# A change to a kernel

A Trainium2 kernel in raw Bass. Each change is traced through the code before it is run; then its result is given, and at the end why.

## The inputs

From the reference program:

~~~python
D_MODEL = 2048
BATCH = 1
SEQ = 256
DEPTH = 1
DEC_BATCH = 8
DEC_SEQ = 1
PAST_LEN = 2048
PAGE_SIZE = 128
NSA_HEADS = 16
NSA_KV_HEADS = 2
NSA_GROUP = NSA_HEADS // NSA_KV_HEADS
NSA_DH = 64
CMP_BLOCK = 32
CMP_STRIDE = 16
CMP_SPAN = CMP_BLOCK // CMP_STRIDE
CMP_HIDDEN = 64
SEL_BLOCK = 64
SEL_TOPK = 16
SEL_FORCE = 1.0e6
NSA_WINDOW = 512
DIL_PAIRS = ((128, 1), (512, 4), (2048, 16))
DIL_GROUPS = len(DIL_PAIRS)
DIL_HPG = 4
DIL_HEADS = DIL_GROUPS * DIL_HPG
DIL_DH = 128
ROPE_THETA = 500000.0
ROPE_FRACTION = 4
RMS_EPS = 1e-6
D_FF = ((8 * D_MODEL + 3 * 256 - 1) // (3 * 256)) * 256
Q_BLOCK = 128
NEG_INF = -1e30
NSA_Q_W = NSA_HEADS * NSA_DH
NSA_KV_W = 3 * 2 * NSA_KV_HEADS * NSA_DH
NSA_GATE_W = 3 * NSA_HEADS
DIL_QKV_W = 3 * DIL_HEADS * DIL_DH
MERGE_W = 2 * D_MODEL
PROJ_W = NSA_Q_W + NSA_KV_W + NSA_GATE_W + DIL_QKV_W + MERGE_W
DIL_OUT_W = DIL_HPG * DIL_DH
kernel_name = 'adaln_nsa_dilated_parallel_decoder_step'
~~~

The reference program's inputs, by name, type and shape:

~~~text
x_prompt: float32 [1, 256, 2048]
x_sample: float32 [8, 1, 2048]
cache_cmp_kv: float32 [1, 160, 128, 2, 2, 64]
cache_sel_kv: float32 [1, 160, 128, 2, 2, 64]
cache_win_kv: float32 [1, 8, 512, 2, 2, 64]
cache_dil1_kv: float32 [1, 8, 128, 2, 4, 128]
cache_dil2_kv: float32 [1, 8, 512, 2, 4, 128]
cache_dil3_kv: float32 [1, 8, 2048, 2, 4, 128]
page_table: int32 [8, 16]
c_prompt: float32 [1, 2048]
c_sample: float32 [8, 2048]
w_ada: float32 [1, 2048, 12288]
b_ada: float32 [1, 12288]
norm1_g: float32 [1, 2048]
w_in: float32 [1, 2048, 10544]
cmp_w1: float32 [1, 2, 32, 64, 64]
cmp_w2: float32 [1, 2, 64, 64]
cmp_pe: float32 [1, 2, 32, 64]
w_br_nsa: float32 [1, 1024, 2048]
w_br_dil: float32 [1, 512, 2048]
w_out: float32 [1, 2048, 2048]
norm2_g: float32 [1, 2048]
w_gate: float32 [1, 2048, 5632]
w_up: float32 [1, 2048, 5632]
w_down: float32 [1, 5632, 2048]
normf_g: float32 [2048]
~~~

## The kernel

This version passes the check below. Parts that the changes do not touch are left out, as marked.

~~~python
from contextlib import ExitStack
import numpy as np
import concourse.bass as bass
import concourse.mybir as mybir
from concourse.alu_op_type import AluOpType as ALU
F32 = mybir.dt.float32
F32R = mybir.dt.float32r
I32 = mybir.dt.int32
U32 = mybir.dt.uint32
ACT = mybir.ActivationFunctionType
AX = mybir.AxisListType
P = 128
# ... lines 13 to 118 left out
class Signal:
    def __init__(self, sem, seen):
        self.sem, self.seen, self.marks, self.n = sem, seen, {}, 0
    def mark(self, *key, by=1):
        self.n += by
        if key:
            assert key not in self.marks, key
            self.marks[key] = self.n
        return self.sem, by
    def at(self, *key):
        if self.seen is None:
            return self.sem, 1
        return self.sem, self.seen[key]
# ... lines 132 to 149 left out
def program(nc, i_, o_, ctx, seen):
# ... lines 151 to 158 left out
    mem = ctx.enter_context(nc.sbuf_tensor("mem", [P, WORDS], F32))
# ... lines 160 to 165 left out
    def part(words, at=None):
# ... lines 167 to 169 left out
        assert a + words <= WORDS, (a + words, WORDS)
# ... lines 171 to 211 left out
    assert top[0] == CMP0 + 2 * 16 * 64
# ... lines 213 to 215 left out
    assert top[0] == CMP0 + CMP_W
# ... lines 217 to 226 left out
    cbsh = mem[:, ctop:ctop + 508]
    chid = mem[:, ctop + 508:ctop + 1016]
    cgl = mem[:, ctop + 1016:ctop + 1524]
    kTcP = mem[:, tmV0:tmV0 + 512].rearrange("p (j n) -> p j n", j=4)
    pbsh, phid, pgl = (mem[:, tmV0 + 512 + 64 * n:tmV0 + 576 + 64 * n].rearrange("p (j n) -> p j n", j=4) for n in range(3))
    pgv = mem[:, tmV0 + 704:tmV0 + 704 + 4 * NBP]
    cmp_p = tmN[:, :, 0:2, :].rearrange("p q j f -> p q (j f)")[:, :, 0:H * NBP].rearrange("p q (x n) -> p q x n", n=NBP)
    cmp_stat = small[:, 40:72].rearrange("p (q x) -> p q x", q=QT)
    cos_at = CONST["cos_nsa"][0]
    cmp_pt = mem[:, cos_at:cos_at + 8 * P].rearrange("p (q f) -> p q f", q=QT)
    class Zone:
        def __init__(self, a, words):
            self.a, self.end = a, a + words
        def take(self, words):
            a = self.a
            self.a += words
            assert self.a <= self.end, (self.a, self.end)
            return a
    def at(a, words):
        return mem[:, a:a + words]
    z_qk, z_dqk = Zone(qk0, (G + 3) * T), Zone(dqk0, 2 * DHEADS * T)
    z_tmn, z_tmv = Zone(dqk0 + 2 * DHEADS * T, QT * 6 * P), Zone(tmV0, QT * DHEADS * P)
    z_tmp, z_const, z_at = Zone(rstd0 + T, 4 * T), Zone(CONST_A, CONST["rowsel"][0] - CONST_A), Zone(at0, 2 * EW + 4 * P)
    slot3 = z_dqk.take(4096)
    c_sample = at(z_tmv.take(CONST["before"][0] - CONST_P), CONST["before"][0] - CONST_P)
    qb = at(z_tmv.take(B * 32), B * 32).rearrange("p (b r) -> p b r", r=32)
    qz = at(z_tmv.take(DHEADS * 64), DHEADS * 64).rearrange("p (j x) -> p j x", x=64)
    dqnew = at(z_tmv.take(96), 96).rearrange("p (j b) -> p j b", b=B)
    dknew = at(z_tmv.take(96), 96).rearrange("p (j b) -> p j b", b=B)
    knew = at(z_tmv.take(16), 16).rearrange("p (j b) -> p j b", b=B)
    pcmp, ptc = at(z_tmv.take(P), P), at(z_tmv.take(P), P)
    imp = at(z_tmv.take(4 * NSEL), 4 * NSEL)
    ranks = at(z_tmv.take(4 * NSEL), 4 * NSEL).rearrange("p (j i) -> p j i", i=NSEL)
    selx = at(z_tmv.take(P), P).rearrange("p (c j) -> p c j", c=4)
    am = at(z_tmv.take(P), P).rearrange("p (c j) -> p c j", c=4)
    gx = at(z_tmv.take(192), 192)
    gate12 = at(z_tmv.take(12), 12).rearrange("p (c r) -> p c r", r=3)
    stat_m, stat_d = (at(z_tmv.take(8), 8).rearrange("p (c r) -> p c r", r=2) for n in range(2))
    stat_n = at(z_tmv.take(2), 2)
    dstat = at(z_tmv.take(8), 8)
    st_m, st_w = (at(z_tmv.take(32), 32) for n in range(2))
    first = z_dqk.a
    before_c, rk = at(z_dqk.take(NSEL * NSEL), NSEL * NSEL), at(z_dqk.take(NSEL * NSEL), NSEL * NSEL).rearrange("p (j i) -> p j i", i=NSEL)
    z_dqk2 = Zone(first, z_dqk.end - first)
    win_at = [z_dqk2.take(1024), z_qk.take(1024), z_qk.take(1024)]
    win = [at(a, 1024).rearrange("p (t f) -> p t f", t=4) for a in win_at]
    SW = 656
    S = [at(z_qk.take(SW), SW), at(z_const.take(SW), SW)]
    PTW = 4 * P + P + 2 * P
    PTs = [at(z_const.take(PTW), PTW) for n in range(2)]
    Sw = at(z_at.take(256), 256).rearrange("p (c u r h) -> p c u r h", c=4, u=2, r=2)
    oR = at(z_at.take(2048), 2048).rearrange("p (c u r f) -> p c u r f", c=4, u=2, r=2)
    st_e = at(z_const.take(P), P)
    KSB = [z_tmp.take(512) for n in range(2)] + [z_tmn.take(512) for n in range(3)] + [z_dqk2.take(512) for n in range(2)]
    kcS, vcS = (at(CMP0 + n * B * P, B * P).rearrange("p (b n) -> p b n", n=P) for n in range(2))
    Ed, PTd = S[0][:, 0:408], PTs[0][:, 0:6 * P]
    oRd = [at(KSB[2], 1024).rearrange("p (b f) -> p b f", f=P), at(KSB[0], P)]
    USES = 16
    def g_slot(w):
        return slot3 if w % 4 == 0 else ring0 + (w % 4 - 1) * SLOT
    def page(b):
        return at(g_slot(b), SLOT).rearrange("p (t f) -> p t f", f=CW)
    def dil_rows(kv, b, g):
        a = g_slot(8 + 4 * kv + b // 2) + b % 2 * 1536 + g * 512
        return at(a, 512)
    def key_buffer(y):
        return at(KSB[y % 7], 512)
    prod = mem[:, region + KT * T:region + (KT + 4) * T].rearrange("p (j t) -> p j t", t=T)
    xs8 = gT[:, 0:B].unsqueeze(1)
    mT = mem[:, region:region + KT * T].rearrange("p (j t) -> p j t", t=T)
    fT = mem[:, region:region + FT * T].rearrange("p (j t) -> p j t", t=T)
    fourth = region + FT * T
    assert fourth + SLOT <= WORDS
    spare = fourth + SLOT
    dead_consts = CONST["cos_nsa"][0]
    def tiles_at(*runs):
        return [a + j * T for a, n in runs for j in range(n)]
    ffn_high = [spare, spare + 2048, spare + 4096 + 4 * T, dead_consts]
    h_high = tiles_at((oN0, 12), (spare + 4096, 4))
    siluP = part(KT * 32).rearrange("p (k c) -> p k c", c=32)
# ... lines 307 to 313 stand in the diff
    def ada_banks(part_):
        return (bank[3], bank[1]) if part_ < ADA_FIRST else (bank[6], bank[7])
    merge_high, wout_high = ffn_high[0:3], ffn_high[3:] + ffn_high[0:3]
    x_high = tiles_at((region + (KT + 4) * T, 24), (spare + 4096, 4))
    x_low = tiles_at((hT0, KT), (oN0, 12))
    m_low = tiles_at((region, KT))
    KD = FT // 4
    down_high = [spare, spare + KD * P, dead_consts, dead_consts + KD * P]
    F_EARLY = 6
    f_high = tiles_at((spare + 2 * KD * P, 4), (ffn_high[2] + 2048, 2), (hT0, 16), (oN0, 12), (spare + 2 * KD * P + 4 * T, 10))
    assert f_high[3] + T <= ffn_high[1] + 2048 <= h_high[12] and f_high[-1] + T <= f_high[4] and f_high[5] + T <= WORDS
    assert dead_consts + 2 * KD * P <= CONST_P + 96
    def half_chunk(a, k, f=0, n=P):
        return piece(a, k * n, F32R)[:, :].rearrange("p (k n) -> p k n", n=n)[:, :, f * P:(f + 1) * P]
    def half_tile(a):
        return piece(a, T, F32R)[:, :]
    def slot_at(s):
        return ring0 + s * SLOT if s < 3 else fourth
    c_rows = mem[:, region:region + D]
    c_sig = facA.rearrange("p j c -> p (j c)")
    x_tm = mem[:, region + 2 * D:region + 4 * D].rearrange("p (q f) -> p q f", q=QT)
    x_ts = mem[:, region + 4 * D:region + 5 * D]
    vec_rows = mem[:, region + 5 * D:region + 5 * D + 2 * P].rearrange("p (u f) -> p u f", u=2)
    assert region + 5 * D + 512 <= fourth
    ada_row = tmp.rearrange("p j t -> p (j t)")[:, 0:512]
    y_tm, y_ts = x_tm, x_ts
    KS0 = mem[:, fourth:fourth + 4096]
    first_pages = [mem[:, a:a + 4096] for a in (hT0, region, region + 4096)]
    def first_page(b):
        return first_pages[0 if b == 0 else 1 + (b - 1) % 2]
    kv_new = mem[:, spare:spare + 2 * B * P]
    kcS0, vcS0 = (kv_new[:, n * B * P:(n + 1) * B * P].rearrange("p (b n) -> p b n", n=P) for n in range(2))
    kv_kept = nc.dram_tensor("kv_kept", (P, 2 * B * P), F32, kind="Internal").ap()
    pages = ctx.enter_context(nc.sbuf_tensor("pages", [P, B], I32))
    runs = ctx.enter_context(nc.sbuf_tensor("runs", [P, B], U32))
    bank = [ctx.enter_context(nc.psum_tensor(f"bank{n}", [P, 512], F32)) for n in range(8)]
    const_loaded = sem("const_loaded")
    pe_, act_, dve_ = signal("pe_step"), signal("act_step"), signal("dve_step")
    outs_stored = signal("outs_stored")
    stage_stored = [signal(f"stage{s}_stored") for s in range(2)]
    cmp_stored, rows_stored = signal("cmp_stored"), signal("rows_stored")
    sample_const, order_loaded = sem("sample_const"), sem("order_of_blocks_loaded")
    slot_in = [signal(f"sample_slot{s}_in") for s in range(4)]
    slot_pages = [signal(f"sample_slot{s}_pages_in") for s in range(4)]
    const_rest, c_loaded, x_loaded, vec_loaded = sem("const_rest"), sem("c_loaded"), sem("x_loaded"), sem("vec_loaded")
    pages_loaded = sem("pages_loaded")
    cmp_loaded = sem("compression_weights_loaded")
    kv_stored, kv_loaded = sem("compressed_kv_stored"), sem("compressed_kv_loaded")
    proj_in = [signal(f"projection_weights{s}_in") for s in range(4)]
    pages_in = [signal(f"pages{s}_in") for s in range(3)]
    win_in = [signal(f"window{s}_in") for s in range(3)]
    caches_copied = signal("caches_copied")
    ada_in = [signal(f"ada_weights{s}_in") for s in range(4)]
    mg_high, mg_low, mg_half = sem("merge_high_parts"), sem("merge_low_parts"), sem("merge_halves_used")
    mg_sig, mg_kept = sem("merge_sigmoids"), sem("merge_kept")
    mg_t = sem("merge_products")
    wo_high, wo_low, wo_half = sem("wout_high_parts"), sem("wout_low_parts"), sem("wout_halves_used")
    wo_t, wo_kept = sem("wout_products"), sem("wout_kept")
    ff_silu, ff_kept = sem("ffn_silu"), sem("ffn_kept")
    ff_high, ff_low, ff_half = sem("ffn_high_parts"), sem("ffn_low_parts"), sem("ffn_halves_used")
    nf_sq, nf_sum, nf_total = sem("last_norm_squares"), sem("last_norm_summed"), sem("last_norm_total")
    dn_high, dn_low, dn_half = sem("down_high_parts"), sem("down_low_parts"), sem("down_halves_used")
    dn_t, dn_kept = sem("down_products"), sem("down_kept")
    w_ld = {ph: [sem(f"{ph}_loaded{s}") for s in range(4)] for ph in ("merge", "wout", "ffn", "down")}
    w_ada, w_in, w_out = i_["w_ada"][0], i_["w_in"][0], i_["w_out"][0]
    w_gate, w_up, w_down = i_["w_gate"][0], i_["w_up"][0], i_["w_down"][0]
    w_bn, w_bd = i_["w_br_nsa"][0], i_["w_br_dil"][0]
    def rows(w, c, n=CW):
        return w[:, c].rearrange("(k p) n -> p k n", p=P)
    def head_rows(kv, c):
        return w_bn[kv * G * DH:(kv + 1) * G * DH, c].rearrange("(k d) n -> d k n", d=DH)
    CHUNKS = [(C_GATE, 48)] + [(C_KV + P * j, P) for j in range(6)] + [(P * j, P) for j in range(8)] \
        + [(C_DIL + P * j, P) for j in range(3 * DHEADS)]
    TILES = [("gate", 0)] + [(("k", "v")[j % 2], j // 2) for j in range(6)] + [("q", j) for j in range(8)] \
        + [(k, h) for k in ("dq", "dk", "dv") for h in range(DHEADS)]
    NT = len(TILES)
    def chunk_low(n):
        return ring0 + n % 4 * 2048
    def chunk_high(n):
        return ring0 + (4 + n % 2) * 2048
    def chunk_piece(a, n, dtype):
# ... lines 395 to 401 stand in the diff
    TURNED = ("k", "v", "dk", "dv")
    def made(n):
        return dve_.at("roped", n) if TILES[n][0] in ROPED else act_.at("raw", n)
    LASTN = NT - 1
    UNITS = [("d", qt, h) for h in range(HG) for qt in range(QT)] + [("n", qt, g) for g in range(G) for qt in range(QT)]
# ... lines 407 to 416 stand in the diff
        if kind == "n":
            return [((2 * kv + br) * W + kb * P, tmN[:, kb, 2 * (br + 1) + 1, kv * DH:(kv + 1) * DH])
                    for kv in range(KVH) for br in range(2) for kb in range(qt + 1)]
        return [(g * W + kb * P, tmV[:, kb, g * HG + h, :]) for g in range(NG) for kb in range(qt + 1)]
    block = ctx.enter_context(nc.Block())
    @block.sync
    def _(sp):
        sp.dma_start(c_rows[0:1, :], i_["c_prompt"]).then_inc(c_loaded, 16)
        sp.dma_start(c_rows[1:1 + B, :], i_["c_sample"]).then_inc(c_loaded, 16)
        sp.dma_start(c_all[:, 0:CONST_A], i_["const"][:, 0:CONST_A]).then_inc(const_loaded, 16)
        sp.dma_start(x_tm, i_["x_prompt"][0].rearrange("(q p) f -> p q f", p=P)).then_inc(x_loaded, 16)
        sp.dma_start(x_ts[0:B, :], i_["x_sample"].rearrange("b o f -> (b o) f")).then_inc(x_loaded, 16)
        def ada_load(a):
            part_, step = a // ADA_STEPS, a % ADA_STEPS
            sp.dma_start(slot(ada_slot(a), ADA_K, D),
                         w_ada[step * ADA_K * P:(step + 1) * ADA_K * P, part_ * D:(part_ + 1) * D].rearrange("(k p) n -> p k n", p=P))\
                .then_inc(*ada_in[ada_slot(a)].mark("w", a, by=16))
        for a in range(NA1):
            if a == 3:
                sp.dma_start(c_all[:, CONST_A:CONST_P], i_["const"][:, CONST_A:CONST_P]).then_inc(const_rest, 16)
            if a >= 3:
                sp.wait_ge(*pe_.at("ada", a - 3))
# ... lines 439 to 445 stand in the diff
            if c == 20:
                sp.wait_ge(kv_stored, 16)
                sp.wait_ge(*pe_.at("hid", "p"))
                sp.dma_start(kcS.rearrange("p b n -> p (b n)"), kv_kept[:, 0:B * P]).then_inc(kv_loaded, 16)
                sp.dma_start(vcS.rearrange("p b f -> p (b f)"), kv_kept[:, B * P:2 * B * P]).then_inc(kv_loaded, 16)
        for a in range(NA1, NA1 + 3):
            sp.wait_ge(*pe_.at("acc", NT - 2 if a == NA1 else NT - 1))
            ada_load(a)
# ... lines 454 to 460 stand in the diff
                sp.dma_start(before_c, i_["const"][:, before_at:CONST_W]).then_inc(order_loaded, 16)
        for b in range(B):
            sp.wait_ge(*(dve_.at("am") if b == 0 else pe_.at("s", NU - 1) if b < 3 else pe_.at("win_used", b - 3)))
            sp.dma_start(win[b % 3], i_["cache_win_kv"][0, b].rearrange("(p t) s h d -> p t (s h d)", t=4))\
                .then_inc(*win_in[b % 3].mark("use", b, by=16))
        for w in range(B, USES):
            kv, q = (w - 8) // 4, w % 4
            sp.wait_ge(*pe_.at("used", w - 4))
            for b in (2 * q, 2 * q + 1):
                for g, (_, d) in enumerate(DIL):
                    src = i_[f"cache_dil{g + 1}_kv"][0, b].rearrange("(n r) s h d -> n r s (h d)", r=d)[:, 0, kv]
                    sp.dma_start(dil_rows(kv, b, g), src)\
                        .then_inc(*slot_in[w % 4].mark(*(("use", w) if (b % 2, g) == (1, NG - 1) else ()), by=16))
        def merge_load(s, col):
            if s < 2:
                sp.dma_start(slot(s), rows(w_in, bass.ds(col, CW))).then_inc(w_ld["merge"][s], 16)
            else:
                for kv in range(KVH):
                    sp.dma_start(slot(2)[kv * DH:(kv + 1) * DH, 0:8, :], head_rows(kv, slice(0, CW))).then_inc(w_ld["merge"][2], 16)
                sp.dma_start(slot(2)[:, 8:12, :], rows(w_bd, slice(0, CW))).then_inc(w_ld["merge"][2], 16)
        for s in range(3):
            sp.wait_ge(*pe_.at("used", 13 + s))
            merge_load(s, (C_MERGE, C_MERGE + D, 0)[s])
        with sp.Fori(1, 8) as i:
            cols = [sp.snap(i * CW + C_MERGE), sp.snap(i * CW + (C_MERGE + D))]
            sp.wait_ge(mg_half, i * 6 - 4)
            merge_load(0, cols[0])
            sp.wait_ge(mg_half, i * 6 - 2)
            merge_load(1, cols[1])
        for i in range(2):
            for s in range(4):
                if i == 0:
                    if s < 3:
                        sp.wait_ge(mg_half, 44 + 2 * s)
                else:
                    sp.wait_ge(wo_half, 2 * s + 2)
                sp.dma_start(slot(s), rows(w_out, slice((4 * i + s) * CW, (4 * i + s + 1) * CW))).then_inc(w_ld["wout"][s], 16)
        for s in range(4):
            sp.wait_ge(wo_half, 10 + 2 * s)
            sp.dma_start(slot(s), rows((w_gate, w_up)[s % 2], bass.ds((s // 2) * CW, CW))).then_inc(w_ld["ffn"][s], 16)
        with sp.Fori(1, 11) as i:
            cols = [sp.snap(i * (2 * CW)), sp.snap(i * (2 * CW) + CW)]
            for s in range(4):
                sp.wait_ge(ff_half, i * 8 + (2 * s - 6))
                sp.dma_start(slot(s), rows((w_gate, w_up)[s % 2], bass.ds(cols[s // 2], CW)))\
                    .then_inc(w_ld["ffn"][s], 16)
        def down_load(s, col):
            sp.dma_start(slot(s, KD), w_down[s * KD * P:(s + 1) * KD * P, col].rearrange("(k p) n -> p k n", p=P))\
                .then_inc(w_ld["down"][s], 16)
        for s in range(4):
            sp.wait_ge(ff_half, 80 + 2 * s + 2)
            down_load(s, bass.ds(0, CW))
        with sp.Fori(1, 8) as i:
            col = sp.snap(i * CW)
            for s in range(4):
                sp.wait_ge(dn_half, i * 8 + (2 * s - 6))
                down_load(s, bass.ds(col, CW))
        for k in range(0, KT, 4):
            sp.wait_ge(*act_.at("y", k + 2))
            sp.wait_ge(*dve_.at("y", k + 3))
            cols = slice(k * P, (k + 4) * P)
            sp.dma_start(o_["y_prompt"][0].rearrange("(q p) f -> p q f", p=P)[:, :, cols], y_tm[:, :, cols])\
                .then_inc(*outs_stored.mark(by=16))
        sp.dma_start(o_["y_sample"].rearrange("b o f -> (b o) f"), y_ts[0:B, :]).then_inc(*outs_stored.mark("y", by=16))
        sp.wait_ge(*outs_stored.at("y"))
        sp.wait_ge(*caches_copied.at("all"))
        for s in range(2):
            sp.wait_ge(*stage_stored[s].at("last"))
        sp.wait_ge(*rows_stored.at("all"))
    @block.gpsimd
    def _(pool):
        def first_gathers():
            for u in range(B):
                if u:
                    pool.wait_ge(*pe_.at(*{1: ("siluT",), 2: ("xT", KT - 1)}.get(u, ("used0", u - 2))))
                src = i_["cache_cmp_kv"][0].rearrange("n (j t) s h d -> (n j) (t s h d)", j=8)
                pool.indirect_dma_start(first_page(u), None, src, bass.IndirectOffsetOnAxis(runs[:, u:u + 1], 0))\
                    .then_inc(*pages_in[u % 3].mark("use", u, by=16))
        def selected_gathers():
            for w in range(B):
                if w == 0:
                    pool.wait_ge(*dve_.at("sample_q"))
                elif w < 4:
                    pool.wait_ge(*pe_.at("ada", NA - 4 + w))
# ... lines 545 to 558 left out
        for c in range(B // 2):
            for eighth, (z, a) in enumerate(copies("dil3", 2048, c, 8)):
                pool.wait_ge(*pe_.at("acc", 3 + (8 * c + eighth) * (NT - 4) // 32))
# ... lines 562 to 577 left out
    def _(pe):
# ... lines 579 to 609 left out
        def ada(a):
            part_, step = a // ADA_STEPS, a % ADA_STEPS
            if step == 0 and part_ not in (0, ADA_FIRST):
                pe.wait_ge(*act_.at("ada_row", part_ - 1))
            pe.wait_ge(*ada_in[ada_slot(a)].at("w", a))
            for k in range(ADA_K):
                for j in range(4):
                    last = mm(ada_banks(part_)[0][32 * j:32 * j + 32, :], siluP[:, step * ADA_K + k, :],
                              slot(ada_slot(a), ADA_K, D)[:, k, j * 512:(j + 1) * 512],
                              start=(step == k == 0), stop=(step == ADA_STEPS - 1 and k == ADA_K - 1))
            last.then_inc(*pe_.mark("ada", a))
        def ada_turn(part_):
            pe.wait_ge(*act_.at("ada_row", part_))
            if part_ not in (0, ADA_FIRST):
# ... lines 624 to 664 left out
        for x in range(NX + 2):
            if x < NA1:
                ada(x)
            sample_compress(x)
            if x and x % ADA_STEPS == 0 and x <= NA1:
                ada_turn(x // ADA_STEPS - 1)
# ... lines 671 to 691 left out
        for n in range(NT + 2):
# ... lines 693 to 712 left out
            if n < NT:
# ... lines 714 to 728 left out
                last.then_inc(*pe_.mark("acc", n))
# ... lines 730 to 741 left out
            if 1 <= n <= NT:
# ... lines 743 to 746 left out
        pe.wait_ge(*dve_.at("roped", NT - DHEADS - 1))
# ... lines 748 to 805 left out
        for u in range(NU + 2):
            if u < NU:
# ... lines 808 to 811 left out
            for a, at_unit in UNIT_OF_STEP.items():
                if at_unit == u:
                    ada(a)
# ... lines 815 to 818 left out
            if 1 <= u <= NU:
# ... lines 820 to 822 left out
            if u in TURN_AT:
                if TURN_AT[u] == ADA_FIRST + 1:
                    pe.wait_ge(*dve_.at("am"))
                    pe.wait_ge(*act_.at("cpt"))
                ada_turn(TURN_AT[u])
            if u == 14:
# ... lines 829 to 831 left out
                pe.wait_ge(*dve_.at("mod", ADA_FIRST))
# ... lines 833 to 891 left out
        def pair_values(c):
# ... lines 893 to 896 left out
            for b in (2 * c, 2 * c + 1):
                for r in range(2):
                    z = (b % 2 * 2 + r) * P
                    probs_ = PTs[c % 2][:, r * 4 * P:(4 - 3 * r) * P + r * 4 * P]
                    for t in range(4 if r == 0 else 1):
                        for g in range(4):
                            values = page(b)[:, 4 * g + t, P:2 * P] if r == 0 else win[b % 3][:, g, P:2 * P]
                            mm(bank[7][32 * g:32 * g + 32, z:z + P], probs_[:, t * P + 32 * g:t * P + 32 * g + 32], values,
# ... lines 905 to 938 left out
        pe.wait_ge(*act_.at("o", NU - 1))
        pe.wait_ge(*dve_.at("max", NU - 1))
# ... lines 941 to 1068 left out
        def ffn(i, first):
            for s in range(4):
                if first and s == 0:
                    pe.wait_ge(ff_low, 2)
                    both_halves(0)
                    continue
                if not first:
                    if s % 2:
                        pe.wait_ge(ff_kept, i * 4 + (s - 3))
                    else:
                        pe.wait_ge(ff_silu, i * 4 + (s - 2))
                for f in range(2):
                    pe.wait_ge(ff_low, i * 8 + (2 * s + f + 1))
                    split_products(bank[2 * s + f][:, 0:T], slot_at(s), ffn_high[(2 * s + f) % 4], f, KT, h_high, h_low,
                                   True, True).then_inc(ff_half, 1)
        ffn(0, True)
        with pe.Fori(1, 11) as i:
            ffn(i, False)
        def down(i, u, first, very_first=False):
            if not first:
                pe.wait_ge(dn_kept, i * 4 + (2 * u - 2))
            for s in range(4):
                for f in range(2):
                    pe.wait_ge(dn_low, i * 16 + (8 * u + 2 * s + f + 1))
                    split_products(bank[2 * u + f][:, 0:T], slot_at(s), down_high[(2 * s + f) % 4], f, KD,
                                   f_high[s * KD:(s + 1) * KD], f_low[s * KD:(s + 1) * KD], s == 0, s == 3,
                                   f"f_low{s}" if very_first and f == 0 else None).then_inc(dn_half, 1)
        pe.wait_ge(ff_silu, 42)
        down(0, 0, True, True)
        pe.wait_ge(ff_kept, 42)
        down(0, 1, True)
        with pe.Fori(1, 4) as i:
            down(i, 0, False)
            down(i, 1, False)
        pe.wait_ge(nf_sum, 16)
        mm(bank[7][:, 0:T], ones, rstd, start=True, stop=True).then_inc(nf_total, 1)
        for k in range(KT):
            pe.wait_ge(*dve_.at("yT", k))
            if k >= 8:
                pe.wait_ge(*(dve_ if k % 2 else act_).at("y", k - 8))
            z = bank[k % 8]
            for q in range(QT):
                turn(z[:, q * P:(q + 1) * P], hT[:, k, q * P:(q + 1) * P], ident)
            turn(z[0:B, TP:TP + P], hT[:, k, TP:T], ident).then_inc(*pe_.mark("y", k))
    def norm_tiles(x):
        k = 2 * (x - 2 * ADA_STEPS - 3)
        return range(k, k + 2) if 0 <= k < KT else ()
    PARTS = [(h, l) for h in range(2) for l in range(2)]
    def pair_columns(x, half, h, l):
        sh, m = 2 * (x % 4 // 2) + h, 4 * (x % 2) + 2 * half
        return KS0[l * DH:(l + 1) * DH, sh * 1024 + m * P:sh * 1024 + (m + 2) * P].rearrange("p (m n) -> p m n", n=P)
    def turned_tokens(x, half, h, l):
        return bank[4 + 2 * (x % 2) + half][h * DH:(h + 1) * DH, :].rearrange("p (m l n) -> p m l n", m=2, l=2)[:, :, l, :]
    @block.scalar
    def _(act):
        A, cp = nc.scalar.activation, nc.scalar.copy
        act.dma_start(pages[:], i_["pages"]).then_inc(pages_loaded, 16)
        act.dma_start(vec_rows[0:96, 0, :], i_["b_ada"][0].rearrange("(j f) -> j f", f=P)).then_inc(vec_loaded, 16)
        for n, v in enumerate((i_["norm1_g"][0], i_["norm2_g"][0], i_["normf_g"])):
            act.dma_start(vec_rows[KT * n:KT * (n + 1), 1, :], v.rearrange("(j f) -> j f", f=P)).then_inc(vec_loaded, 16)
        act.dma_start(cmp_all, i_["cmp_all"]).then_inc(cmp_loaded, 16)
        act.wait_ge(*pe_.at("siluT"))
        A(c_sig, bank[0][:, 0:KT * 9], ACT.Sigmoid).then_inc(*act_.mark("sig"))
        for k in range(KT + 1):
            if k < KT and k % 2 == 0:
                act.wait_ge(*pe_.at("xT", k))
                cp(xT[:, k, :], bank[2 + k % 4][:, 0:T]).then_inc(*act_.mark("xT", k))
            if k >= 1:
                act.wait_ge(*(act_ if k % 2 else dve_).at("xT", k - 1))
                if k >= 5:
                    act.wait_ge(*dve_.at("sq", k - 5))
                A(tmp[:, (k - 1) % 4, :], xT[:, k - 1, :], ACT.Square).then_inc(*act_.mark("sq", k - 1))
        def ada_out(part_):
            act.wait_ge(*pe_.at("ada", (part_ + 1) * ADA_STEPS - 1))
            if part_ >= 1:
                act.wait_ge(*pe_.at("ada_turn", part_ - 1))
            cp(ada_row, ada_banks(part_)[0][:, :]).then_inc(*act_.mark("ada_row", part_))
        act.wait_ge(*dve_.at("ms", "n1"))
        A(rstd, rstd, ACT.Sqrt).then_inc(*act_.mark("root", "n1"))
        act.wait_ge(*pe_.at("pe"))
# ... lines 1149 to 1155 stand in the diff
            cp(chunk_piece(chunk_high(n), n, F32R), chunk_piece(chunk_low(n), n, F32)).then_inc(*act_.mark("w_high", n))
        NX = 4 * B
        for x in range(NX + 3):
            if x and x % ADA_STEPS == 0 and x <= NA1:
                ada_out(x // ADA_STEPS - 1)
            for k in norm_tiles(x):
                act.wait_ge(*dve_.at("hs", "n1", k))
                A(hT[:, k, 0:TP], hT[:, k, 0:TP], ACT.Identity, bias=modT[:, k, 0:1]).then_inc(*act_.mark("h", "n1", k))
            if x < NX:
                act.wait_ge(*pe_.at("cx", x, 0))
                for h, l in PARTS:
                    cp(pair_columns(x, 0, h, l), turned_tokens(x, 0, h, l)).then_inc(*act_.mark(*(("cx", x) if (h, l) == (1, 1) else ())))
            for k in norm_tiles(x):
                act.wait_ge(*act_.at("h", "n1", k))
                cp(half_tile(n1_high[k]), hT[:, k, :]).then_inc(*act_.mark("n1_high", k))
            if x in (NX - 3, NX - 2):
                weights_high(x - NX + 3)
            if x >= 4 and x % 4 == 0:
                b = x // 4 - 1
                act.wait_ge(*pe_.at("hid", b))
                cp(cbsh[0:64].rearrange("p (j n) -> p j n", j=4)[:, :, 0:NBS],
                   bank[0][64:128, :].rearrange("p (j n) -> p j n", j=4)[:, :, 1:NBS + 1]).then_inc(*act_.mark("bsh", b))
                act.wait_ge(*dve_.at("hid", b))
                A(cgl[0:64].rearrange("p (j n) -> p j n", j=4)[:, :, 0:NBS],
                  chid[0:64].rearrange("p (j n) -> p j n", j=4)[:, :, 0:NBS], ACT.Gelu_apprx_tanh).then_inc(*act_.mark("gelu", b))
            if x >= 5 and x % 4 == 1:
                b = x // 4 - 1
                act.wait_ge(*pe_.at("kvc", b))
                cp(kcS0[:, b, 0:NBS], bank[2][:, 0:NBS]).then_inc(*act_.mark())
                cp(vcS0[0:NBS, b, :], bank[2][0:NBS, P:2 * P]).then_inc(*act_.mark("kvc", b))
        act.wait_ge(*act_.at("kvc", B - 1))
        act.dma_start(kv_kept, kv_new).then_inc(kv_stored, 16)
        def norm(tag, gate):
            if tag != "n1":
                act.wait_ge(*dve_.at("ms", tag))
                A(rstd, rstd, ACT.Sqrt).then_inc(*act_.mark("root", tag))
            if gate is None:
                return
            for k in range(KT):
                act.wait_ge(*dve_.at("hs", tag, k))
                A(hT[:, k, 0:TP], hT[:, k, 0:TP], ACT.Identity, bias=modT[:, gate * KT + k, 0:1])\
                    .then_inc(*act_.mark(*(("h", tag) if k == KT - 1 else ("h", tag, k))))
        tiles = dict(enumerate(TILES))
        stores = [0, 0]
        def tm(n):
            kind, j = TILES[n]
            if kind not in TURNED:
                return
            act.wait_ge(*pe_.at("tm", n))
            z = bank[6 + n % 2]
            zq = z[:, 0:TP].rearrange("p (q f) -> p q f", q=QT)
            if kind in "kv":
                dst, row = tmN[:, :, 2 * j + (kind == "v"), :], 2 * j + (kind == "v")
            elif kind == "dv":
                dst, row = tmV[:, :, j, :], 6 + DHEADS + j
            else:
                u = (j // 2) % 2
                if j >= 4 and j % 2 == 0:
                    act.wait_ge(*stage_stored[u].last())
                dst, row = stage[:, u, :, (j % 2) * P:(j % 2 + 1) * P], 6 + j
            cp(dst, zq).then_inc(*act_.mark())
            cp(tmS[0:B, row, :], z[0:B, TP:TP + P]).then_inc(*act_.mark("tm", n))
            if kind == "dk" and j % 2:
                u, g, hh = (j // 2) % 2, j // HG, (j % HG) - 1
                act.wait_ge(*act_.last())
                o = o_[f"p_dil{g + 1}"][0, 0]
                if g == 0:
                    act.dma_start(o[:, 0, hh:hh + 2, :].rearrange("t h d -> t (h d)"), stage[:, u, 1, :])\
                        .then_inc(*stage_stored[u].mark(by=16))
                else:
                    act.dma_start(o[:, 0, hh:hh + 2, :].rearrange("(q p) h d -> p q (h d)", p=P), stage[:, u, :, :])\
                        .then_inc(*stage_stored[u].mark(*(("last",) if j >= DHEADS - 4 else ()), by=16))
            if kind == "v":
                act.wait_ge(*act_.last())
                name = ("cmp", "sel", "win")[j]
                act.dma_start(o_["p_" + name][0, 0].rearrange("(q p) s h d -> p q (s h d)", p=P),
                              tmN[:, :, 2 * j:2 * j + 2, :].rearrange("p q j f -> p q (j f)"))\
                    .then_inc(*(cmp_stored.mark("p_cmp", by=16) if j == 0 else rows_stored.mark(by=16)))
                dst = o_["s_" + name][0, :, 0] if j < 2 else o_["s_win"][0, :, WIN - 1]
                act.dma_start(dst.rearrange("b s h d -> b (s h d)"),
# ... lines 1236 to 1252 left out
        for n in range(NT + 2):
            if n < NT:
                act.wait_ge(*pe_.at("acc", n))
                if n + 2 < NT:
# ... lines 1257 to 1290 left out
        for n in range(NT):
# ... lines 1292 to 1307 left out
        for u in range(NU + 2):
            if u - 1 in PART_END:
                ada_out(PART_END[u - 1])
            if u < NU:
# ... lines 1312 to 1326 left out
            if 1 <= u <= NU:
# ... lines 1328 to 1369 left out
        act.wait_ge(*pe_.at("pv", NU - 1))
# ... lines 1371 to 1515 left out
    def _(dve):
# ... lines 1517 to 1577 left out
        for x in range(NX + 3):
            if x > 2 and x % ADA_STEPS == 2 and x <= NA1 + 2:
                ada_mod(x // ADA_STEPS - 1)
            if x == 2 * ADA_STEPS + 2:
# ... lines 1582 to 1630 left out
        for n in range(NT):
            kind, j = TILES[n]
            if n + 2 < NT:
# ... lines 1634 to 1686 left out
        dve.wait_ge(*pe_.at("acc", NT - 1))
# ... lines 1688 to 1744 left out
                link(v.tensor_tensor(rk[0:H], rk[0:H], const("before")[0:H].rearrange("p (j i) -> p j i", i=NSEL), ALU.mult))
# ... lines 1746 to 1782 left out
        for u in range(NU):
# ... lines 1784 to 1826 left out
            if u - 1 in TURN_AT:
                ada_mod(TURN_AT[u - 1])
# ... lines 1829 to 1867 left out
        dve.wait_ge(*pe_.at("pv", NU - 1))
# ... lines 1869 to 2061 left out
        def down(i, u, before, kept_before=True, very_first=False):
# ... lines 2063 to 2108 left out
~~~

## The check

Each version is built for the chip and then run in the instruction-level simulator with its race detector on. The run must end, and the outputs must be finite and agree with the reference within bounds. A version can fail by a data race, a semaphore race, a deadlock, NaN or inf, wrong values, a read of memory that it has not written, or a refusal by the build. The simulator fills memory that was never written with NaN and refuses most reads of bytes that still belong to an earlier tile. The race detector takes semaphore waits and drains, with what follows from them, as order. Queue order serves between TensorE's matmuls and transposes, except in the row-tile case below; on another engine it does not order a compute instruction's write after an earlier compute instruction's read, whatever the distance. It also counts as data races, when nothing orders them, two engines on one PSUM bank and 32-partition quadrant, reads included; two matmuls from different row tiles of one tiling mode into one bank and quadrant; and two Pool instructions in which different Q7 cores both read or both write the same 16 partitions, the cores being counted from each operand's start partition. A wait on an engine's compute instruction covers its earlier compute instructions. Most reads of SBUF or PSUM bytes last written under another tensor's name are refused, padding included.

## Change 1, to the kernel above

~~~diff
--- before.py
+++ after.py
@@ -307,7 +307,7 @@
     ADA_PARTS, ADA_K = 6, 2
     ADA_STEPS = KT // ADA_K
     NA = ADA_PARTS * ADA_STEPS
-    ADA_FIRST = 3
+    ADA_FIRST = 4
     NA1 = ADA_FIRST * ADA_STEPS
     def ada_slot(a):
         return a % 3 if a < NA1 else (a - NA1) % 3
@@ -395,7 +395,7 @@
         w = CHUNKS[n][1]
         return piece(a, KT * w, dtype)[:, :].rearrange("p (k n) -> p k n", n=w)
     def acc_bank(n):
-        return (1, 3, 0, 2)[n % 4]
+        return (1, 3, 0, 2)[n % 4] if n else 7
     n1_high = tiles_at((oN0, 12), (at0 + 1024 + 2 * T, 3), (rstd0, 1))
     n1_low = tiles_at((hT0, KT))
     ROPED = ("k", "q", "dq", "dk")
@@ -407,10 +407,10 @@
     ND = HG * QT
     NU = len(UNITS)
     NF = NA - NA1
-    UNIT_OF_STEP = {NA1 + i: i if i < 2 else i - 1 for i in range(NF)}
+    UNIT_OF_STEP = {NA1 + i: i * (NU - 2) // (NF - 1) for i in range(NF)}
     PART_END = {UNIT_OF_STEP[(p + 1) * ADA_STEPS - 1]: p for p in range(ADA_FIRST, ADA_PARTS)}
-    TURN_AT = {10: ADA_FIRST, 21: ADA_FIRST + 1, NU + 1: ADA_FIRST + 2}
-    assert max(UNIT_OF_STEP.values()) == NU - 2 and NF == 3 * ADA_STEPS
+    TURN_AT = {12: ADA_FIRST, NU + 1: ADA_FIRST + 1}
+    assert NF == 2 * ADA_STEPS and max(PART_END) == NU - 2 and min(PART_END) <= 10
     def blocks(u):
         kind, qt, h = UNITS[u]
         W = P * (qt + 1)
@@ -439,7 +439,7 @@
             ada_load(a)
         for c, (col, n) in enumerate(CHUNKS):
             if c < 4:
-                sp.wait_ge(*pe_.at("ada", NA1 - 3 if c < 2 else NA1 - 2))
+                sp.wait_ge(*pe_.at("ada", NA1 - 2 if c < 2 else NA1 - 1))
             else:
                 sp.wait_ge(*pe_.at("acc", c - 4))
             sp.dma_start(chunk_piece(chunk_low(c), c, F32), rows(w_in, slice(col, col + n))).then_inc(*proj_in[c % 4].mark("proj", c, by=16))
@@ -454,7 +454,7 @@
         for a in range(NA1 + 3, NA):
             sp.wait_ge(*pe_.at("ada", a - 3))
             ada_load(a)
-            if a == NA1 + 12:
+            if a == NA1 + 9:
                 sp.wait_ge(*dve_.at("sample_q"))
                 before_at = CONST["before"][0]
                 sp.dma_start(c_sample, i_["const"][:, CONST_P:before_at]).then_inc(sample_const, 16)
@@ -1149,7 +1149,7 @@
         cp(peb[0:64, :], bank[1][0:64, 0:2]).then_inc(*act_.mark("peb"))
         def weights_high(n):
             if n < 2:
-                act.wait_ge(*pe_.at("ada", NA1 - 1))
+                act.wait_ge(*pe_.at("ada", NA1 - 3))
             act.wait_ge(*proj_in[n % 4].at("proj", n))
             if n >= 2:
                 act.wait_ge(*pe_.at("acc", n - 2))
~~~

### Trace

1. Hunks in order.
   - `ADA_FIRST` goes 3 to 4. `ADA_STEPS` = 8 and `NA` = 48, so `NA1` goes 24 to 32. This moves `ada_slot`, `ada_banks` and every split at `NA1`.
   - `acc_bank(0)` becomes bank 7 instead of bank 1.
   - `UNIT_OF_STEP`, `TURN_AT` and the assert change: 16 steps spread over 24 units.
   - Chunk loads 0 to 3 wait on `ada` 30 and 31.
   - The sample constants load at a = 41.
   - `weights_high` for n < 2 waits on `ada` 29.

2. Loop lengths in the compression phase. NX = 4·8 = 32.
   - PE runs x = 0..33. `ada(x)` covers 0..31, and x = 32 gives `ada_turn(3)`.
   - ACT runs x = 0..34 and reaches `ada_out(3)` at x = 32.
   - DVE tests `x % ADA_STEPS == 2 and x <= NA1 + 2`, so x = 34, the last trip, gives `ada_mod(3)`.
   All four parts are emitted.

3. Part 3 now uses banks 3 and 1. Can the first projections meet their readers? `ada_turn(3)` waits on `act_.at("ada_row", 3)`, so the ACT read of bank 3 is over before acc 1 writes it. Bank 1 is read by DVE in `ada_mod(3)`, and acc 0 would have followed directly; that use moves to bank 7. Acc 4 is the next writer of bank 1. Its operand waits are in lines left out, so only the printed order is recorded: DVE emits `ada_mod(3)` before its projection loop.

4. Bank 7 for acc 0. `turned_tokens(31, 1, ...)` is bank 4 + 2 + 1 = 7, the second half, whose reader is not ACT in the printed code. The hidden products for b = 7 consume `KS0` filled from it. The waits of those products are not shown. The turned outputs use `bank[6 + n % 2]`, so `tm` for n = 1 is the next bank 7 write, and the chain through tile 1 is partly hidden. No printed line contradicts the order.

5. Ring slots at the end of the first phase. `ada_slot(a) = a % 3` gives a = 29 slot 2, a = 30 slot 0, a = 31 slot 1. Chunks 0 and 1 lie at `ring0` and `ring0 + 2048`, which is slot 0 (4096 words); chunks 2 and 3 are slot 1; `chunk_high` is slot 2. The new waits are 30 = `NA1 - 2` for slot 0, 31 = `NA1 - 1` for slot 1, and 29 = `NA1 - 3` in `weights_high`. All three match the last reader of their slot.

6. Could ACT stall PE at x = 29? `weights_high(0)` waits for chunk 0, which waits for `ada(30)`. PE runs `ada(30)` first in trip 30. Its load waits only on `ada` 27. ACT has already copied its half of `cx` 29 and done `gelu` 6 at x = 28. The printed waits contain no cycle.

7. The unit schedule, i·22//15: 0, 1, 2, 4, 5, 7, 8, 10, 11, 13, 14, 16, 17, 19, 20, 22. So `PART_END` = {10: 4, 22: 5}, and the assert holds (16 steps, max 22, min 10). `ada(40)` at unit 11 waits for `ada_row` 4, which ACT emits at the start of its u = 11. Before the change the pair was 14 and 15, the same distance. `ada_turn(4)` runs at u = 12, `ada_mod(4)` at DVE u = 13, and PE waits for it at u = 14. The last turn at NU + 1 = 25 is part 5 and takes the `am` and `cpt` waits. DVE's `ada_mod` for it lies after the loop, in lines left out.

8. Sample constants. a = 41 first waits on `ada` 38, i = 6, unit 8. The old a = 36 waited on `ada` 33, i = 9, also unit 8. The next weights held back are a = 42, needed at unit 14 rather than 12, so there is more slack.

9. Who takes over the ring after the last ada step? The second phase has `(a - NA1) % 3`, now with NA1 = 32: a = 44 gives 12 % 3 = 0, a = 45 gives slot 1, a = 46 gives slot 2, a = 47 gives 15 % 3 = slot 0. With NA1 = 24 the values were 45 slot 0, 46 slot 1, 47 slot 2. So the last three steps have rotated by one slot.

10. The pages gathered by Pool use `page(b)` at `g_slot(b)`: slot3 for w % 4 = 0, else `ring0 + (w % 4 - 1) * SLOT`. That is w = 1 slot 0, w = 2 slot 1, w = 3 slot 2. The waits are `pool.wait_ge(*pe_.at("ada", NA - 4 + w))`, so 45, 46, 47, and the diff does not alter them.
   - w = 2 waits on 46; slot 1 was last read by 45. Covered.
   - w = 3 waits on 47; slot 2 was last read by 46. Covered.
   - w = 1 waits on 45; slot 0 is last used by 47. Not covered.

11. Following w = 1. SP issues the load of a = 47 into slot 0 after `sp.wait_ge(*pe_.at("ada", 44))`, which PE reaches at unit 17. PE reads that slot in `ada(47)` at unit 22. Pool is released at `ada(45)`, unit 19, and gathers page rows for b = 1 into the same words. Nothing printed orders the gather with the weight DMA, nor with PE's reads, three units later. The gather's own issue line is left out, but `page(1)` fixes its destination and the printed branch gives its wait. The Trainium skill's DMA page says nothing orders DMAs across the 16 engines and that only the completion semaphore does. Two DMA writes, and a DMA write against a matmul read, therefore share slot 0 unordered. Values could be wrong too, but the race comes first.

12. Weighing. The bank moves, the slot waits of the first phase and the schedule close as far as printed lines go. The hidden post-loop `ada_mod` call is a small risk of a build error. The rotated slots against `NA - 4 + w` are a fault on every schedule: the w = 1 gather overlaps ada step 47's slot. The forecast is a data race on SBUF ring slot 0.

Verdict before the run: it fails with a data race (chance of passing: 4 in 100).

### Result

The version failed with a data race.

~~~text
RaceCondition: Single-core race (core 0)
WRITE(mem) without proper synchronization with prior op WRITE(piece0_57) that updates ada_weights0_in to 272, but this WRITE only waited on ada_weights0_in >= 256. Both are SDMA packets (numbered per (queue, engine) ring, over the whole run, in the order their producers registered them): prior is packets on HWDGE queue of SP (qSPDynamicHW) engines 0,1,2,3,4,5,6,7,8,9,10,11,12,13,14,15 (#108 on engine 0); current is packets on SWDGE queue 0 (qPoolDynamic) engines 0,1,2,3,4,5,6,7,8,9,10,11,12,13,14,15 (#41 on engine 0): different DMA queues, and nothing but a waited semaphore orders packets acro [cut]
Prior Instruction I-267 :  SP DMACopy wait:S[pe_step]>=332 out=[dt.float32@piece0_57_set:[[4096, 128], [2048, 2], [1, 2048]]] in=[dt.float32@in_w_ada_set+22030336:[[12288, 128], [1572864, 2], [1, 2048]]] queue=qSPDynamicHW mode=Copy oob_is_err=True cce_op=AluOpType.bypass single_packet=False ant_dge_precooked=True  update:S[ada_weights0_in]+=16
Current Instruction I-600 :  PL DMACopy out=[dt.float32@mem_set+17408:[[53192, 128], [1, 4096]]] in=[dt.float32@in_cache_sel_kv_set:[[4096, 1280], [1, 4096]], dt.uint32@runs_set+1:[[8, 128], [1, 1]], R[Pool_last_index_598]] queue=qPoolDynamic mode=Copy oob_is_err=True cce_op=AluOpType.bypass single_packet=False ant_dge_precooked=False  update:S[sample_slot1_pages_in]+=16
~~~

## Trying a fix

Step 11 found it: prior I-267 is step 47's load, slot 0's seventeenth (272); 256 is step 44's. Current I-600 is the `runs` column 1 gather. The text is cut at "acro". Pool's waits must follow the rotation: 47, 45, 46; this spares the slot map SP's loads rely on.

~~~diff
--- before.py
+++ after.py
@@ -542,5 +542,5 @@
                     pool.wait_ge(*dve_.at("sample_q"))
                 elif w < 4:
-                    pool.wait_ge(*pe_.at("ada", NA - 4 + w))
+                    pool.wait_ge(*pe_.at("ada", (NA - 1, NA - 3, NA - 2)[w - 1]))
                 else:
                     pool.wait_ge(*pe_.at("used", w - 4))
~~~

Page 1 now waits for PE's last read of slot 0, and PE has waited for that weight load, so both accesses precede the gather. Pages 2 and 3 wait for 45 and 46. Pool already had to reach step 47 for page 3, so a new deadlock would need page 1 to be consumed before unit 22, which is unlikely. The remaining risk is a hidden fault in the bank 7 handover or later bank reuse. Chance of passing: 83 in 100.

The patched version passed the check.

The run confirms that holding page 1's gather until `ada(47)` removes the race and that the bank, wait and schedule changes pass with it; the patched version was not run on a chip. It cures the fault and keeps the whole change. It holds pages 2 and 3 longer than their slots need: their waits come after that one in Pool's order, so none of the three gathers starts before PE has finished step 47. The lines that first use page 1 are left out, but the run ended, so no wait for page 1 holds back step 47.

## Why change 1 failed

The two DMAs write the same words from different queues, and only a waited semaphore orders such writes; the message and the Trainium skill's DMA page both say so. Before the change `NA1` was 24, so steps 45, 46 and 47 used slots 0, 1 and 2, and `NA - 4 + w` named the last reader of each slot that w = 1, 2 and 3 overwrite. A chip is exposed too: either transfer may land last, and `ada(47)` may read page data.

The trace in hindsight. Steps 9 to 11 decided it and hold: the rotation 1, 2, 0 against waits 45, 46, 47, with w = 1 the only uncovered gather. Steps 3, 4 and 7 leaned on left-out lines: the bank 1 reader, the operand waits of `acc` 4, the reader of bank 7's second half, and the last `ada_mod` call. The patched version keeps those bank and schedule changes, so the check finds no fault there, nor in the first-phase waits of steps 5 and 6 or the a = 41 load of step 8. The race of the gather with the matmul reads of `ada(47)`, also in step 11, follows from the same early wait, though the message does not name it.

To carry over. When a constant that enters a modulo for ring slots changes, recompute which slot each of the last steps uses and check that the wait of every later user of the ring covers its slot's last reader, above all where the wait is counted from the end, as in `NA - 4 + w`; compare the first steps with the slots' previous users as well.
